# A change to a kernel

A Trainium2 kernel in raw Bass. Each change is traced through the code before it is run; then its result is given, and at the end why.

## The inputs

From the reference program:

~~~python
D_MODEL = 1024
BATCH = 1
SEQ = 256
DEPTH = 2
N_MIXERS = 4
D_FF = 2816
MEM_LEN = 256
X_HEADS = 4
X_HEAD_DIM = 128
X_WIDTH = X_HEADS * X_HEAD_DIM
POOL_WINDOWS = (2, 4, 8, 16)
POOL_GROUPS = len(POOL_WINDOWS)
POOL_GROUP_DIM = D_MODEL // POOL_GROUPS
DIFF_HEAD_DIM = 64
DIFF_HEADS = D_MODEL // (2 * DIFF_HEAD_DIM)
DIFF_QK = DIFF_HEADS * 2 * DIFF_HEAD_DIM
DIFF_V = DIFF_HEADS * 2 * DIFF_HEAD_DIM
Q_BLOCK = 128
MLSTM_HEADS = 4
MLSTM_HEAD_DIM = D_MODEL // MLSTM_HEADS
MLSTM_CONV = 4
MLSTM_CHUNK = 64
GLA_HEADS = 4
GLA_KEY_DIM = D_MODEL // 2 // GLA_HEADS
GLA_VALUE_DIM = D_MODEL // GLA_HEADS
GLA_GATE_RANK = 16
GLA_TAU = 16.0
GLA_CHUNK = 64
NORM_EPS = 1e-6
SUBLN_EPS = 1e-5
POOL_IN = D_MODEL + X_WIDTH
DIFF_IN = 2 * DIFF_QK + DIFF_V + X_WIDTH
MLSTM_IN = 4 * D_MODEL + 2 * MLSTM_HEADS + X_WIDTH
GLA_IN = 2 * GLA_HEADS * GLA_KEY_DIM + 2 * D_MODEL + GLA_GATE_RANK + X_WIDTH
MIX_OUT = D_MODEL + X_WIDTH
DEPTH_2 = 1
N_MEM = 256
NEG_INF = -1e30
def setup_inputs(seed=0):
    out = dict(first_inputs(seed))
    for name, value in second_inputs(seed + 1).items():
        if name != "x":
            out[name + "_2"] = value
    return out
def setup_inputs(seed=0):
    import zlib
    import numpy as np
    out = dict(_drawn_inputs(seed))
    spreads = {}
    factors = {'mem_norm_g': 5.274, 'diff_norm_g': 3.784}
    for name, (base, spread) in spreads.items():
        noise = np.random.default_rng([zlib.crc32(name.encode()), seed]).standard_normal(out[name].shape)
        drawn = base * np.exp(spread * noise) if base else spread * noise
        out[name] = __import__('jax').numpy.asarray(drawn.astype(out[name].dtype))
    for name, factor in factors.items():
        out[name] = (out[name] * factor).astype(out[name].dtype)
    return out
~~~

## The kernel

This version passes the check below. Parts that the changes do not touch are left out, as marked.

~~~python
import math
from contextlib import ExitStack
import numpy as np
import concourse.bass as bass
from concourse import mybir
F32 = mybir.dt.float32
F32R = mybir.dt.float32r
ALU = mybir.AluOpType
ACT = mybir.ActivationFunctionType
AX = mybir.AxisListType
P = 128
D = 1024
S = 256
KT = D // P
D_FF = 2816
MID_TILES = D_FF // P
CHUNK = 2048
POOL_WINDOWS = (2, 4, 8, 16)
RAW = 3
RING = 3
COLS = CHUNK // KT
PAIRS = MID_TILES // 2
MEM_TILE = 0
LAM_INIT = 0.8 - 0.6 * math.exp(-0.3 * 1)
HEADS = 8
# ... lines 26 to 42 left out
def tables():
# ... lines 44 to 76 left out
        lg = np.log(1.0 - 2.0 ** (-5.0 - h))
        d = np.arange(S)[None, :] - p[:, None]
        d = np.where(d >= 0, np.exp(lg * np.maximum(d, 0)), 0.0) * 64 ** -0.5
        decay += [d, d[:, 0:P]]
# ... lines 81 to 89 stand in the diff
        self.chunks = []
        self.bank_reader = []
        self.c = self.e = self.read = self.m = self.y = self.j = self.u = self.aux = 0
# ... lines 93 to 101 left out
        self.acc_taken = None
        self.y_copied = 0
        self.draining = False
        self.acc_j = 0
        self.late_steps = set()
# ... lines 107 to 110 left out
        self.moves, self.move_behind = {}, {}
    def add(self, kind, **k):
        k["kind"] = kind
        self.items.append(k)
        return k
    def chunk(self, kind, source, amid=None, **k):
        self.chunks.append(source)
        item = dict(k, kind=kind, c=self.c, opened=amid is not None)
        if amid:
            self.add("open", chunk=item)
            amid()
        self.items.append(item)
        self.c += 1
        return item
# ... lines 125 to 140 left out
    def prep(self, gain, resid, last_down=None, double=False, wait=False):
        it = self.add("prep", gain=gain, resid=resid, first=self.acts, acts_free=self.acts_users,
                      x_new=self.x_new, y=self.y, y_chunk=self.y_chunk, x_turned=self.x_turned, n=self.stat,
                      double=double, wait=wait)
# ... lines 145 to 149 left out
        self.acc_taken = ("acts_lo", self.acts)
# ... lines 151 to 156 left out
    def mem_prep(self, gain, kts, tiles, source):
        self.add("mem_prep", gain=gain, kts=kts, tiles=tiles, source=source, first=self.mem,
                 users=self.c if source == "mem2" else 0)
        self.mem += len(kts)
    def post_norm(self, gain):
        self.add("post_sums", gain=gain, y=self.y, y_chunk=self.y_chunk, n=self.stat, y_copied=self.y_copied)
        self.y_copied += 4
        self.acc_taken = ("y_copied", self.y_copied)
        self.statistic("y", "y")
    def down(self, source_name, idx, pairs, mid=None):
        for n, (pair, tiles) in enumerate(pairs):
            if n:
                yield
            last = n == len(pairs) - 1
            self.last_down = self.chunk(
                "down", (source_name, idx, "rows", pair), None if last else mid, tiles=tiles, first=(n == 0),
                last=last, mixed=max(self.tile_at[t] for t in tiles), j=self.acc_j, acc_taken=self.acc_taken,
# ... lines 174 to 186 stand in the diff
        self.used("x")
        for t in range(2):
            self.bank_reader.append(("mid_done", 2 * (self.m + p) + t + 1))
# ... lines 190 to 192 left out
    def to_read(self, n):
        for _ in range(n):
            self.read += 1
            self.bank_reader.append(("prod_read", self.read))
# ... lines 197 to 219 stand in the diff
        self.y_chunk = self.c
    def project(self, source, col, dest, at, of="x", mid=None, factors=None):
        self.chunk("cols", (*source, "cols", col), mid, dest=dest, at=at, of=of, e=self.e, factors=factors,
# ... lines 223 to 225 left out
    def project_tokens(self, source, col, dest, at, of="x", mid=None, between=None):
        for k_half in range(2):
            self.chunk("rows_half", (*source, "half", (k_half, col)), mid, e=self.e, k_half=k_half, dest=dest, at=at,
                       of=of, acts=self.acts if of == "x" else self.mem, free=self.bank_free(2))
            self.used(of)
            if between and k_half == 0:
# ... lines 232 to 238 left out
    def ticks(self, groups):
        todo = [[(unit, comp) for unit in group for comp in range(unit["comps"])] for group in groups]
        first, first_u, rest = self.j, self.u, 0
        slot_free, shown = set(), set()
# ... lines 243 to 335 left out
    tiles = dims // P
# ... lines 337 to 342 left out
        self.pl, self.units, self.which = pl, units, which
# ... lines 344 to 387 left out
    def downs(slot, name, idx, pairs, between=None):
# ... lines 389 to 392 left out
    tiles = [MEM_TILE + kt for kt in range(KT)]
# ... lines 394 to 410 left out
    slot = slots(ticks)
# ... lines 412 to 434 left out
    down = pl.down("pool_w_out", 0, pairs_of(4, 5, 0, 1, 2, 3))
# ... lines 436 to 455 left out
    slot = slots(ticks, norms)
    def query(pair, mid=slot):
        pl.project(w, pair * COLS, "q", 2 * pair, mid=mid,
                   factors=[2.0 ** (h + 1) * 64 ** -0.5 for h in (2 * pair, 2 * pair + 1)])
    def key(pair, mid=slot):
# ... lines 461 to 508 left out
    slot = slots(ticks, norms)
    def roped_slot(dest, at, which, read, units=()):
# ... lines 511 to 558 left out
    slot = slots(ticks)
# ... lines 560 to 583 left out
    name, idx, how, at = source
    w = inputs[name][idx]
    if how == "gate_up":
        pair, k_half = at
# ... lines 588 to 590 left out
        k_half, col = at
# ... lines 592 to 598 left out
        out.reshape(4, 32, 2, D)[...] = v
    elif how == "rows":
        v = w[2 * P * at:2 * P * (at + 1)].reshape(2, P, D).transpose(1, 0, 2)
        out.reshape(P, 2, D)[...] = v
    else:
        out.reshape(P, 8, COLS)[...] = w.reshape(8, P, COLS).transpose(1, 0, 2)
def build(nc, A, plan):
    items = plan.items
    N = plan.c
    assert len(plan.chunks) == N
    with ExitStack() as ctx:
        def sb(name, shape, dt=F32):
            return ctx.enter_context(nc.sbuf_tensor(name, shape, dt))
        def sem(name):
            return ctx.enter_context(nc.semaphore(name))
        raw = sb("raw", [P, RAW, CHUNK])
# ... lines 615 to 619 left out
        mix_h = sb("mix_h", [P, 12, S], F32R)
        mix_l = sb("mix_l", [P, 12, S], F32R)
# ... lines 622 to 682 left out
        acc_bank = [ctx.enter_context(nc.psum_tensor(f"acc{b}", [P, 512], F32)) for b in range(4)]
        prod_bank = [ctx.enter_context(nc.psum_tensor(f"prod{b}", [P, 512], F32)) for b in range(2)]
        aux = ctx.enter_context(nc.psum_tensor("aux", [P, 512], F32))
        o_bank = ctx.enter_context(nc.psum_tensor("o_bank", [P, 2, S], F32))
        acc = [b[:] for b in acc_bank]
# ... lines 688 to 690 left out
        raw_loaded = [sem(f"raw_loaded{n}") for n in range(RAW)]
# ... lines 692 to 699 left out
        late_tabs_loaded = sem("late_tabs_loaded")
# ... lines 701 to 705 left out
        lo_done = sem("lo_done")
        chunk_used = sem("chunk_used")
# ... lines 708 to 713 left out
        early_blocks_moved = sem("early_blocks_moved")
        late_blocks_moved = sem("late_blocks_moved")
        mid_hi = sem("mid_hi")
        mid_lo = sem("mid_lo")
# ... lines 718 to 752 left out
        by_name = {"acts_lo": acts_lo, "y_copied": y_copied, "exp_done": exp_done, "decayed": decayed,
                   "max_done": max_done, "hn_scaled": hn_scaled, "roped": roped, "mixed": mixed, "gated": gated,
                   "turned_read": turned_read, "rb_done": rb_done, "mid_lo": mid_lo, "aux_done": aux_done,
                   "prod_read": prod_read, "mid_done": mid_done, "turned": turned, "o_done": o_done}
        def score_at(j):
            if j in plan.late_steps:
                return prod_flat[0]
            return score[j % 2]
        def turned_at(unit):
            return aux[:] if unit["late"] else acc[2]
        def output_at(unit):
            if unit["out_tiles"] == 2 or unit["half"] == 0:
                return o_bank[:].rearrange("p a b -> p (a b)")
            return prod_flat[1] if unit["late_v"] else acc[3]
        def group_bank(it, g):
            return (prod[it["e"] % 2], prod[(it["e"] + 1) % 2], aux[:].rearrange("p (a b) -> p a b", a=2), o_bank)[g]
        def reader(engine, told):
            if told:
                engine.wait_ge(by_name[told[0]], told[1])
# ... lines 772 to 777 stand in the diff
            return slice(k * 512, (k + 1) * 512)
        def tokens(t):
            return slice(t * P, (t + 1) * P)
# ... lines 781 to 791 left out
        def _(sp):
            weights = A["weights"]
            sp.dma_start(vecs[:], A["vecs"]).then_inc(vecs_loaded, 16)
            for c in range(2):
                for k in range(4):
                    if k % 2 == 0:
                        kt = 4 * c + k
                        sp.dma_start(q_t[:, kt:kt + 2], A["x_t"][:, kt:kt + 2]).then_inc(xt_loaded[kt // 2], 16)
                    sp.dma_start(raw[:, c, quarter(k)], weights[c][:, quarter(k)]).then_inc(piece_loaded[c][k], 16)
            for k in range(4):
                sp.dma_start(raw[:, 2, quarter(k)], weights[2][:, quarter(k)]).then_inc(piece_loaded[2][k], 16)
            sp.dma_start(x[:], A["x"]).then_inc(x_loaded, 16)
            sp.dma_start(tabs[:, 0:FIRST_TABLES], A["tabs"][:, 0:FIRST_TABLES]).then_inc(tabs_loaded, 16)
            for c in range(RAW, N):
                sp.wait_ge(lo_done, c - RAW + 1)
                sp.dma_start(raw[:, c % RAW], weights[c]).then_inc(raw_loaded[c % RAW], 16)
                if c in plan.move_behind:
                    m = plan.move_behind[c]
                    sp.wait_ge(blocks_turned, plan.moves[m])
                    sp.wait_ge(mid_lo, m)
                    move_blocks(sp, (0, 1), early_blocks_moved)
            first = items[-1]["x_new"]
            for b in range(4):
                t, cols = piece(b)
                sp.wait_ge(x_new, first + b + 1)
                sp.dma_start(A["out"][:, t, cols], x[:, t, cols]).then_inc(stored, 16)
            sp.wait_ge(stored, 64)
        @block.gpsimd
        def _(pool):
            pool.memset(mem_v[:, 0, 0:512], 0.0).then_inc(ready, 1)
            state = {"own": 0}
            def own(ins):
                ins.then_inc(pool_step, 1)
                state["own"] += 1
                pool.wait_ge(pool_step, state["own"])
            def statistic(it):
# ... lines 828 to 830 left out
                else:
                    pool.wait_ge(squared, plan.squares[n])
# ... lines 833 to 844 left out
            for it in items:
                kind = it["kind"]
                if kind == "stat":
# ... lines 848 to 853 left out
                    if it["n"] == 0:
                        pool.wait_ge(chunk_used, 1)
                        pool.dma_start(tabs[:, FIRST_TABLES:], A["tabs"][:, FIRST_TABLES:]).then_inc(late_tabs_loaded, 16)
# ... lines 857 to 860 left out
                elif kind == "up" and it["k_half"] and it["m"] in plan.moves:
                    pool.wait_ge(blocks_turned, plan.moves[it["m"]])
                    pool.wait_ge(mid_lo, it["m"])
# ... lines 864 to 882 left out
        def _(pe):
# ... lines 884 to 895 left out
            def token_passes(out, slot, a, still_hi, still_lo, first, last):
                wh, wl = w_hi[:, slot, a:a + 512], w_lo[:, slot, a:a + 512]
                pe.matmul(out, still_hi, wh, start=first, stop=False, skip_group_check=True)
                pe.matmul(out, still_hi, wl, start=False, stop=False, skip_group_check=True)
                return pe.matmul(out, still_lo, wh, start=False, stop=last, skip_group_check=True)
# ... lines 901 to 904 left out
            def turn_half(it, h):
                pe.wait_ge(x_new, it["x_new"] + 2 * h + 2)
                for j in range(2):
                    bank = acc[2 * h + j]
                    for i in range(2):
                        kt = 4 * h + 2 * j + i
                        for t in range(2):
                            mm = pe.transpose(bank[:, i * S + t * P:i * S + (t + 1) * P],
                                              x[:, t, kt * P:(kt + 1) * P], ident)
                    mm.then_inc(x_turned, 1)
# ... lines 915 to 917 left out
            def turn_mid(it):
                pe.wait_ge(mid_done, 2 * it["m"] + 2)
                reader(pe, it["aux_reader"])
                for n in range(2):
                    for t in range(2):
                        mm = pe.transpose(aux[:, n * S + t * P:n * S + (t + 1) * P],
                                          mid_tok[it["m"] % 2][:, t, tokens(n)], ident)
                mm.then_inc(aux_done, 1)
            def columns_chunk(it, parts):
# ... lines 927 to 930 left out
                for kt in [kt for part in parts for kt in range(4 * part, 4 * part + 4)]:
                    if seen[it["of"]] < it["acts"]:
                        pe.wait_ge(lo_done_of, it["acts"] if it["of"] == "mem2" else it["acts"] - KT + kt + 1)
                    for half in range(2):
                        mm = column_passes(bank[:, half], slot, kt * COLS + half * P, hi[:, base + kt],
# ... lines 936 to 938 left out
                if 1 in parts:
                    seen[it["of"]] = it["acts"]
                    mm.then_inc(chunk_used, 1)
            def tokens_chunk(it, parts):
                of = it["of"]
                lo_done_of, hi, lo, base = operand(of)
                slot, k_half = it["c"] % RING, it["k_half"]
                for t in parts:
                    if k_half == 0 and it["c"] != 2:
                        reader(pe, it["free"][t])
                    for k in range(4):
                        kt = 4 * k_half + k
# ... lines 951 to 954 left out
                        mm = token_passes(up_bank(it, t), slot, k * 512, hi[:, base + kt, tokens(t)],
                                          lo[:, base + kt, tokens(t)], kt == 0, kt == KT - 1)
                    if t == 0:
                        if k_half:
                            mm.then_inc(half_done, 1)
                        turn_pending()
                if 1 in parts:
# ... lines 962 to 985 stand in the diff
                reader(pe, it["acc_taken"])
                for j in (it["j"] - 2, it["j"] - 1):
                    reader(pe, plan.score_reader.get(j))
# ... lines 989 to 992 left out
            def group_chunk(it):
                pe.wait_ge(acts_lo, it["acts"])
                for g in range(4):
# ... lines 996 to 999 left out
                    for half in range(2):
                        for n in range(2):
                            mm = column_passes(group_bank(it, g)[:, half], it["c"] % RING,
                                               (2 * g + n) * COLS + half * P, acts_h[:, 2 * g + n],
                                               acts_l[:, 2 * g + n], n == 0, n == 1)
                    mm.then_inc(group_done if g < 3 else chunk_used, 1)
                seen["x"] = it["acts"]
            def chunk(it, parts):
                if 0 in parts:
                    if it["c"] >= RAW:
                        pe.wait_ge(lo_done, it["c"] + 1)
                    for told in it["late_readers"]:
                        reader(pe, told)
                    if it["kind"] == "down":
                        if "mid" in it:
                            pe.wait_ge(mid_lo, it["mid"] + 1)
                        else:
                            pe.wait_ge(mixed, it["mixed"])
                        if it["first"]:
                            free_accumulators(it)
                if it["kind"] == "cols":
                    columns_chunk(it, parts)
                elif it["kind"] == "group":
                    group_chunk(it)
                elif it["kind"] == "down":
                    down_chunk(it, parts)
                else:
                    tokens_chunk(it, parts)
            def scores(it):
# ... lines 1029 to 1039 left out
                for t in range(2):
                    for unit, comp, j in it["S"]:
# ... lines 1042 to 1045 left out
                        if unit["table"] == "decay":
                            at, width = ((0, 256), (256, 128))[t]
                            mm = pe.matmul(bank[:, at:at + width], dests[k][r0:r1, kt, t * P:(t + 1) * P],
                                           dests[q][r0:r1, qt, S - width:S], start=True, stop=True)
                        else:
                            at, width = unit["shape"][t]
                            for n in range(unit["tiles"]):
                                mm = pe.matmul(bank[:, at:at + width], dests[q][r0:r1, qt + n, t * P:(t + 1) * P],
                                               dests[k][r0:r1, kt + n, 0:width], start=(n == 0),
                                               stop=(n == unit["tiles"] - 1))
                        if t == 1:
                            mm.then_inc(score_done, 1)
            def turn_weights(it):
# ... lines 1059 to 1068 left out
                for m in range(2):
                    for t, (at, width) in enumerate(unit["shape"]):
                        if m * P < width:
                            mm = pe.transpose(bank[:, out:out + P], p_slots[j % 3][:, at + m * P:at + (m + 1) * P],
                                              ident)
                            out += P
                mm.then_inc(turned, 1)
            def outputs(it):
# ... lines 1077 to 1098 left out
                for n in range(unit["out_tiles"]):
                    for t in range(2):
                        for unit, j in it["V"]:
# ... lines 1102 to 1109 left out
                            mm = pe.matmul(out[:, to], vt[:, 1, c:c + w], src[:, late], start=False, stop=True,
                                           skip_group_check=True)
                            if n == unit["out_tiles"] - 1:
                                mm.then_inc(o_done, 1)
# ... lines 1114 to 1120 left out
            def first_chunk(it):
                for k in range(4):
                    pe.wait_ge(acts_lo, k + 1)
                    piece_ready(0, k)
                    for t in range(2):
                        mm = token_passes(prod_flat[t], 0, k * 512, acts_h[:, k, tokens(t)], acts_l[:, k, tokens(t)],
                                          k == 0, False)
                mm.then_inc(chunk_used, 1)
# ... lines 1129 to 1135 stand in the diff
                    first_chunk(it)
                elif kind == "open":
                    chunk(it["chunk"], (0,))
                elif kind in ("up", "cols", "rows_half", "down", "group"):
                    chunk(it, (1,) if it.get("opened") else (0, 1))
# ... lines 1141 to 1150 stand in the diff
                    elif it["wait"]:
                        pending.extend(((it, 0), (it, 1)))
                    else:
                        turn_half(it, 0)
                        pending.append((it, 1))
                elif kind == "spread":
                    pe.wait_ge(rstd_done, it["stat"])
                    reader(pe, it["aux_reader"])
                    for t in range(2):
                        mm = pe.matmul(aux[:, t * P:(t + 1) * P], rstd[it["slot"]][:, t:t + 1].broadcast_to([P, P]),
                                       ident, start=True, stop=True)
                    mm.then_inc(aux_done, 1)
                elif kind == "tick":
                    tick(it)
                elif kind == "rope":
                    pe.wait_ge(prod_read, it["read"])
                    reader(pe, it["aux_reader"])
                    pe.matmul(aux[:], table("perm_" + it["which"]),
                              dests[it["dest"]][:, it["at"]:it["at"] + 2, :].rearrange("p a b -> p (a b)"),
                              start=True, stop=True).then_inc(aux_done, 1)
                elif kind == "head_turn":
                    pe.wait_ge(hn_scaled, it["scaled"])
                    reader(pe, it["aux_reader"])
                    for h in range(2):
                        for t in range(2):
                            mm = pe.transpose(aux[:, h * S + t * P:h * S + (t + 1) * P], hn_on[:, h, t], ident)
                    mm.then_inc(aux_done, 1)
        @block.scalar
        def _(act):
            state = {"split": 0, "target": RING}
            def split(c):
                act.wait_ge(raw_loaded[c % RAW], 16 * (c // RAW))
                if c >= RING:
                    act.wait_ge(chunk_used, c - RING + 1)
                act.copy(w_hi[:, c % RING], raw[:, c % RAW]).then_inc(hi_done, 1)
            def flush(upto=None):
                upto = state["target"] if upto is None else upto
                while state["split"] < min(upto, N):
                    split(state["split"])
                    state["split"] += 1
            def square(source, b, n):
                t, cols = piece(b)
# ... lines 1193 to 1198 stand in the diff
                    kt = 2 * bank + i
                    act.activation(acts_h[:, kt], acc[bank][:, i * S:(i + 1) * S], ACT.Copy,
                                   scale=gain_col(it["gain"], kt)).then_inc(acts_hi, 1)
            def split_piece(c, k):
                act.wait_ge(piece_loaded[c][k], 16)
                act.copy(w_hi[:, c, quarter(k)], raw[:, c, quarter(k)]).then_inc(hi_done if k == 3 else piece_hi, 1)
# ... lines 1205 to 1207 left out
            for it in items:
                kind = it["kind"]
                if kind in ("open", "hi"):
# ... lines 1211 to 1216 stand in the diff
                            if t:
                                act.wait_ge(chunk_used, it["c"] + 1)
                            else:
                                act.wait_ge(half_done, it["half"])
# ... lines 1221 to 1234 stand in the diff
                                act.wait_ge(chunk_used, it["c"] + 1)
                            else:
                                act.wait_ge(half_done, it["half"])
# ... lines 1238 to 1242 left out
                    elif kind == "group":
                        for g in range(4):
                            if g < 3:
                                act.wait_ge(group_done, g + 1)
                            else:
                                act.wait_ge(chunk_used, it["c"] + 1)
                            for half in range(2):
                                act.activation(mix_h[:, 2 * g + half], group_bank(it, g)[:, half], ACT.Copy,
# ... lines 1251 to 1260 stand in the diff
                        act.activation(acts_h[:, kt], q_t[:, kt], ACT.Copy, scale=gain_col(it["gain"], kt)
                                       ).then_inc(acts_hi, 1)
                        split_piece(kt // 4, kt % 4)
                    for k in range(4):
                        split_piece(2, k)
                    state["split"] = RAW
                    act.wait_ge(x_loaded, 16)
                    for b in range(4):
                        t, cols = piece(b)
                        ins = square(x[:, t, cols], b, 0)
                    ins.then_inc(squared, 1)
                elif kind == "prep":
                    flush(state["target"] - 1)
                    act.wait_ge(chunk_used, it["acts_free"])
                    act.wait_ge(acts_lo, it["first"])
# ... lines 1276 to 1281 left out
                    for b in (2, 3):
                        act.wait_ge(x_new, it["x_new"] + b + 1)
                        t, cols = piece(b)
                        ins = square(x[:, t, cols], b, it["n"])
                        if b == 2 and it["resid"] != "post":
                            flush()
                    ins.then_inc(squared, 1)
                    acts_pair(it, 2)
                    acts_pair(it, 3)
                elif kind == "second_squares":
                    for b in range(4):
                        act.wait_ge(xf_done, b + 1)
                        t, cols = piece(b)
                        ins = square(x[:, t, cols], b, it["n"])
                    ins.then_inc(squared, 1)
                elif kind == "post_sums":
                    flush(state["target"] - 1)
                    for b in range(4):
                        if b < 3:
                            act.wait_ge(acc_done, it["y"] + b - 2)
                        else:
                            act.wait_ge(chunk_used, it["y_chunk"])
                        square(acc[b], b, it["n"]).then_inc(y_squared, 1)
                elif kind == "mem_squares":
                    act.wait_ge(mem_tok_loaded, 16 * (it["which"] + 1))
                    for b in range(4):
                        t, cols = piece(b)
                        ins = square(mem_tok[:, t, cols], b, it["n"])
                    ins.then_inc(squared, 1)
                elif kind == "mem_prep":
                    act.wait_ge(mem_loaded, 16 if it["source"] == "mem" else 32)
                    if it["users"]:
                        act.wait_ge(chunk_used, it["users"])
                    for kt, tile in zip(it["kts"], it["tiles"]):
                        act.activation(mix_h[:, tile], mem_sources[it["source"]][:, kt], ACT.Copy,
                                       scale=gain_col(it["gain"], kt)).then_inc(mem_hi, 1)
# ... lines 1318 to 1320 left out
                elif kind == "tick":
# ... lines 1322 to 1326 left out
                    for unit, comp, j in it["S"]:
# ... lines 1328 to 1332 left out
                        for t, (at, width) in enumerate(unit["shape"]):
                            ins = act.activation(p_slots[j % 3][:, at:at + width], src[:, at:at + width], ACT.Exp,
# ... lines 1335 to 1343 left out
                elif kind == "pool_split":
                    act.wait_ge(chunk_used, it["acts_free"])
                    act.wait_ge(acts_lo, it["first"])
                    for kt in it["kts"]:
                        act.wait_ge(pooled, 4 - kt // 2)
                        act.copy(acts_h[:, kt], pooled_u[:, kt]).then_inc(acts_hi, 1)
                elif kind == "head_sum":
# ... lines 1351 to 1354 left out
                    for t in range(2):
                        ins = act.activation(hn_unread[:, h % 2, t], output_at(it["unit"])[:, tokens(t)], ACT.Square,
                                             accum_out=hn_ss[:, h % 4, t:t + 1])
                    ins.then_inc(hn_squared, 1)
                elif kind == "head_turn":
                    tile = HN_TILE[it["which"]] + 2 * it["pair"]
                    act.wait_ge(aux_done, it["aux"] + 1)
                    out = mix_h[:, tile:tile + 2].rearrange("p a b -> p (a b)")
                    if it["which"] == "diff":
                        act.activation(out, aux[:], ACT.Copy, scale=lam[:, 9:10]).then_inc(mix_hi, 1)
                    else:
                        act.copy(out, aux[:]).then_inc(mix_hi, 1)
# ... lines 1367 to 1370 left out
        def _(dve):
            state = {"split": 0, "target": RING, "own": 0}
            def split(c):
                dve.wait_ge(hi_done, c + 1)
                dve.tensor_tensor(w_lo[:, c % RING], raw[:, c % RAW], w_hi[:, c % RING].bitcast(F32),
                                  ALU.subtract).then_inc(lo_done, 1)
            def split_piece(c, k):
# ... lines 1378 to 1381 left out
                dve.tensor_tensor(w_lo[:, c, quarter(k)], raw[:, c, quarter(k)], w_hi[:, c, quarter(k)].bitcast(F32),
                                  ALU.subtract).then_inc(lo_done if k == 3 else piece_lo, 1)
            def flush(upto=None):
                upto = state["target"] if upto is None else upto
                while state["split"] < min(upto, N):
                    split(state["split"])
                    state["split"] += 1
            def own(ins):
                ins.then_inc(dve_step, 1)
                state["own"] += 1
                dve.wait_ge(dve_step, state["own"])
            def lo_pair(it, bank):
                dve.wait_ge(acts_hi, it["first"] + 2 * bank + 2)
                for i in range(2):
                    kt = 2 * bank + i
# ... lines 1397 to 1402 stand in the diff
                    dve.scalar_tensor_tensor(out=x[:, t, cols], in0=ybuf[:, t, cols], scalar=rstd["y"][:, t:t + 1],
                                             in1=x[:, t, cols], op0=ALU.mult, op1=ALU.add).then_inc(x_new, 1)
                    return
                if b < 3:
                    dve.wait_ge(acc_done, it["y"] + b - 2)
                else:
                    dve.wait_ge(chunk_used, it["y_chunk"])
                dve.scalar_tensor_tensor(out=x[:, t, cols], in0=acc[b], scalar=it["resid"], in1=x[:, t, cols],
                                         op0=ALU.mult, op1=ALU.add).then_inc(x_new, 1)
            def weights(unit, comp, j):
# ... lines 1413 to 1419 left out
                elif unit["out"] != "norm":
                    dve.wait_ge(exp_done, unit["max_n"][comp])
                    own(dve.reciprocal(small[:, j % 3, 6:8], small[:, j % 3, 4:6]))
                    for t, (at, width) in enumerate(unit["shape"]):
                        ins = dve.tensor_scalar(p[:, at:at + width], p[:, at:at + width], small[:, j % 3, 6 + t:7 + t],
                                                None, ALU.mult)
                    ins.then_inc(weights_done, 1)
                elif comp:
                    dve.wait_ge(exp_done, unit["max_n"][comp])
                    first, second = small[:, (j - 1) % 3, 4:6], small[:, j % 3, 4:6]
# ... lines 1430 to 1435 left out
                    for t, (at, width) in enumerate(unit["shape"]):
                        ins = dve.scalar_tensor_tensor(
                            out=p[:, at:at + width], in0=p[:, at:at + width], scalar=small[:, j % 3, 2 + t:3 + t],
                            in1=p_slots[(j - 1) % 3][:, at:at + width], op0=ALU.mult, op1=ALU.add)
                    ins.then_inc(weights_done, 1)
            def tick(it):
                for unit, comp, j in it["F"]:
                    weights(unit, comp, j)
                for unit in it["L"]:
                    dve.wait_ge(o_hi, unit["o_hi"])
                    for n in range(unit["out_tiles"]):
                        dve.tensor_tensor(mix_l[:, unit["tile"] + n], output_at(unit)[:, n * S:(n + 1) * S],
                                          mix_h[:, unit["tile"] + n].bitcast(F32), ALU.subtract).then_inc(mixed, 1)
                for unit, comp, j in it["S"]:
# ... lines 1450 to 1453 left out
                    if unit["shape"] is FULL:
                        dve.tensor_reduce(small[:, j % 3, 0:2], src.rearrange("p (a b) -> p a b", a=2), AX.X, ALU.max,
                                          negate=True).then_inc(max_done, 1)
                    else:
                        for t, (at, width) in enumerate(unit["shape"]):
                            ins = dve.tensor_tensor_reduce(
# ... lines 1460 to 1462 left out
                        ins.then_inc(max_done, 1)
# ... lines 1464 to 1466 left out
            for it in items:
                kind = it["kind"]
                if kind == "open":
                    flush()
# ... lines 1471 to 1485 stand in the diff
                            if it["turned"] and t == 0:
                                dve.wait_ge(aux_done, it["turned"])
                            out, up, gate = mid_tok[m % 2][:, t], up_bank(it, t)[:, S:2 * S], gate_s[:, t]
                            if m in plan.moves:
# ... lines 1490 to 1493 left out
                        if m in plan.moves:
                            dve.wait_ge(mid_done, 2 * m + 2)
                            dve.transpose(mid_blocks, four[:, 1, :]).then_inc(blocks_turned, 1)
                    elif kind == "rows_half" and it["k_half"] and it["dest"] != "rg":
                        dve.wait_ge(rstd_done, it["stat"])
                        for t in range(2):
                            if t:
                                dve.wait_ge(chunk_used, c + 1)
# ... lines 1502 to 1507 left out
                    elif kind == "cols":
                        dve.wait_ge(rb_done, it["rb"])
                        dve.wait_ge(chunk_used, c + 1)
# ... lines 1511 to 1520 left out
                        else:
                            for n in range(2):
                                ins = dve.scalar_tensor_tensor(out=out[:, n], in0=prod[it["e"] % 2][:, n],
                                                               scalar=factors[n], in1=r, op0=ALU.mult, op1=ALU.mult)
                            ins.then_inc(prod_read, 1)
                    elif kind == "group":
                        for g in range(4):
                            for half in range(2):
                                tile = 2 * g + half
                                dve.wait_ge(mix_hi, it["mix_hi"] + 2 * g + 2)
                                dve.scalar_tensor_tensor(
                                    out=mix_l[:, tile], in0=group_bank(it, g)[:, half],
                                    scalar=gain_col("pool_scale", tile), in1=mix_h[:, tile].bitcast(F32),
# ... lines 1534 to 1545 stand in the diff
                        dve.scalar_tensor_tensor(out=acts_l[:, kt], in0=q_t[:, kt], scalar=gain_col(it["gain"], kt),
                                                 in1=acts_h[:, kt].bitcast(F32), op0=ALU.mult, op1=ALU.subtract
                                                 ).then_inc(acts_lo, 1)
                        split_piece(kt // 4, kt % 4)
                    for k in range(4):
                        split_piece(2, k)
                    state["split"] = RAW
# ... lines 1553 to 1574 left out
                elif kind == "post_sums":
                    dve.wait_ge(gain_row_loaded, 16 * (it["row"] + 1))
                    for b in range(4):
                        t, cols = piece(b)
                        dve.wait_ge(y_squared, it["y_copied"] + b + 1)
                        dve.tensor_tensor(ybuf[:, t, cols], acc[b], grow[:, cols], ALU.mult).then_inc(y_copied, 1)
                    dve.wait_ge(y_copied, it["y_copied"] + 4)
                elif kind == "mem_prep":
                    for n, (kt, tile) in enumerate(zip(it["kts"], it["tiles"])):
                        dve.wait_ge(mem_hi, it["first"] + n + 1)
                        dve.scalar_tensor_tensor(out=mix_l[:, tile], in0=mem_sources[it["source"]][:, kt],
                                                 scalar=gain_col(it["gain"], kt), in1=mix_h[:, tile].bitcast(F32),
                                                 op0=ALU.mult, op1=ALU.subtract).then_inc(mem_lo, 1)
                elif kind == "scale_x":
                    dve.wait_ge(xf_done, 4)
                    dve.wait_ge(rstd_done, it["stat"])
                    for t in range(2):
                        ins = dve.tensor_scalar(x[:, t], x[:, t], rstd["one"][:, t:t + 1], None, ALU.mult)
                    own(ins)
                elif kind == "store":
                    dve.wait_ge(rstd_done, plan.stat)
# ... lines 1596 to 1667 left out
                    tile = HN_TILE[it["which"]] + 2 * it["pair"]
# ... lines 1669 to 1677 left out
    plan.score_reader, plan.squares = {}, {}
# ... lines 1679 to 1688 left out
    for it in plan.items:
        kind = it["kind"]
# ... lines 1691 to 1777 left out
        if kind in ("up", "rows_half"):
# ... lines 1779 to 1788 left out
        if kind in ("cols", "rows_half", "group", "up"):
            it["late_readers"], late_readers = late_readers, []
    assert n["mixed"] == plan.mixed
def kernel(**inputs):
# ... lines 1793 to 1795 left out
    plan = make_plan()
    number(plan)
    weights = np.empty((plan.c, P, CHUNK), np.float32)
    for n, source in enumerate(plan.chunks):
# ... lines 1800 to 1808 left out
    rows = np.stack([gains[name] for name in ("final_norm_g", "g_post_mix", "g_post_cross", "g_post_ffn")])
    rows = np.ascontiguousarray(np.broadcast_to(rows[:, None, :], (4, P, D)))
# ... lines 1811 to 1816 left out
    A = {k: nc.dram_tensor(f"in_{k}_dram", a.shape, F32, kind="ExternalInput").ap() for k, a in arrays.items()}
    A["out"] = nc.dram_tensor("out_dram", (P, 2, D), F32, kind="ExternalOutput").ap()
# ... lines 1819 to 1822 left out
~~~

## The check

Each version is built for the chip and then run in the instruction-level simulator with its race detector on. The run must end, and the outputs must be finite and agree with the reference within bounds. A version can fail by a data race, a semaphore race, a deadlock, NaN or inf, wrong values, a read of memory that it has not written, or a refusal by the build. The simulator fills memory that was never written with NaN and refuses most reads of bytes that still belong to an earlier tile.

## Change 1, to the kernel above

~~~diff
--- before.py
+++ after.py
@@ -81,9 +81,9 @@
     put("decay", np.concatenate(decay, 1))
     return t
 def by_blocks(m):
-    return m >= PAIRS and m % PAIRS < PAIRS - 1
+    return m >= 4
 def mid_tile(m):
-    return 8 + 2 * (m % 2) if m < PAIRS else 6 + 2 * (m % 3)
+    return 8 + 2 * (m % 2)
 class Plan:
     def __init__(self):
         self.items = []
@@ -174,13 +174,19 @@
                 turn=None)
         self.y += 3
         self.y_chunk = self.c
+    def turn_mid(self, m):
+        self.add("turn_mid", m=m, aux=self.aux)
+        self.aux += 1
     def up(self, source, p):
         for k_half in range(2):
             self.chunk("up", (*source, "gate_up", (p, k_half)), k_half=k_half, e=self.e, m=self.m + p, of="x",
                        acts=self.acts, free=self.bank_free(2))
-            if k_half == 0 and p and not by_blocks(self.m + p - 1):
-                self.add("turn_mid", m=self.m + p - 1, aux=self.aux)
-                self.aux += 1
+            m = self.m + p - 1
+            if p and not by_blocks(m):
+                if m == 1:
+                    self.turn_mid(k_half)
+                elif m and k_half == 0:
+                    self.turn_mid(m)
         if by_blocks(self.m + p):
             self.moves[self.m + p] = len(self.moves) + 1
             self.move_behind[self.c - 1 + 2 + RAW] = self.m + p
@@ -197,23 +203,19 @@
         self.e += n
     def ffn_down(self, source, p):
         m = self.m + p
-        item = self.chunk("down", (*source, "block_rows" if by_blocks(m) else "rows", p), tiles=[mid_tile(m), mid_tile(m) + 1],
-                          first=(p == 0), last=(p == PAIRS - 1), mid=m, j=self.acc_j, acc_taken=self.acc_taken,
-                          turn=None, turn_mid=None)
-        if p == PAIRS - 2:
-            item["turn_mid"] = self.add("turn_mid", m=m + 1, aux=self.aux)
-            self.aux += 1
+        item = self.chunk("down", (*source, "block_rows" if by_blocks(m) else "rows", p), first=(p == 0),
+                          last=(p == PAIRS - 1), mid=m, j=self.acc_j, acc_taken=self.acc_taken, turn=None,
+                          moved=m + 1 if p == PAIRS - 2 else None)
         return item
     def ffn(self, up, down, idx, between=()):
         between = list(between)
-        lag = 2 if by_blocks(self.m) else 1
         for p in range(PAIRS):
             self.up((up, idx), p)
-            if p >= lag:
-                self.ffn_down((down, idx), p - lag)
+            if p >= 2:
+                self.ffn_down((down, idx), p - 2)
             if between and p >= 2:
                 between.pop(0)()
-        for p in range(PAIRS - lag, PAIRS):
+        for p in range(PAIRS - 2, PAIRS):
             self.last_down = self.ffn_down((down, idx), p)
         self.m += PAIRS
         self.y += 3
@@ -772,6 +774,9 @@
         def up_bank(it, t):
             return acc[2 + t] if it["c"] in (2, 3) else prod_flat[(it["e"] + t) % 2]
         moved = mid_moved_to.rearrange("p (a t n j) -> p n t a j", a=4, t=2, n=2)
+        def mid_parts(m):
+            tile = mid_tile(m)
+            return [mix[:, tile:tile + 2] for mix in (mix_h, mix_l)]
         def in_blocks(ap):
             return ap.rearrange("p (t a j) -> p t a j", t=2, a=4)
         def quarter(k):
@@ -962,24 +967,26 @@
                     if k_half:
                         seen[of] = it["acts"]
                     mm.then_inc(chunk_used, 1)
+            def down_tiles(it):
+                if "mid" in it:
+                    return [(part_h, part_l) for part_h, part_l in zip(*[[part[:, n] for n in range(2)]
+                                                                         for part in mid_parts(it["mid"])])]
+                return [(mix_h[:, tile], mix_l[:, tile]) for tile in it["tiles"]]
             def down_chunk(it, parts):
                 slot = it["c"] % RING
                 for b in [b for part in parts for b in (2 * part, 2 * part + 1)]:
                     t = b % 2
                     if b == 2 and it["first"]:
                         free_late_accumulators(it)
-                    if b == 2 and it["c"] == 4:
+                    if b == 2 and it["c"] == 6:
                         pe.wait_ge(mid_done, 4)
-                    for n, tile in enumerate(it["tiles"]):
-                        mm = token_passes(acc[b], slot, n * D + 512 * (b // 2), mix_h[:, tile, tokens(t)],
-                                          mix_l[:, tile, tokens(t)], it["first"] and n == 0, it["last"] and n == 1)
+                    for n, (high, low) in enumerate(down_tiles(it)):
+                        mm = token_passes(acc[b], slot, n * D + 512 * (b // 2), high[:, tokens(t)], low[:, tokens(t)],
+                                          it["first"] and n == 0, it["last"] and n == 1)
                     if it["last"] and b < 3:
                         mm.then_inc(acc_done, 1)
                     if b == 3:
                         mm.then_inc(chunk_used, 1)
-                    if b == 1 and it.get("turn_mid"):
-                        turn_mid(it["turn_mid"])
-                        turned_early.add(it["turn_mid"]["m"])
                     if b == 2 and it["turn"]:
                         turn_half(it["turn"], 0)
             def free_accumulators(it):
@@ -1129,7 +1136,6 @@
             pe.wait_ge(ready, 1)
             for _ in range(6):
                 pe.matmul(aux[:, 0:S], mem_v[:, 0, 0:P], mem_v[:, 0, S:2 * S], start=True, stop=True)
-            turned_early = set()
             for it in items:
                 kind = it["kind"]
                 if kind == "up" and it["c"] == 0:
@@ -1141,10 +1147,7 @@
                 elif kind == "turn_mid":
                     if it["m"] == 0:
                         pe.wait_ge(tabs_loaded, 16)
-                    elif it["m"] == PAIRS - 1:
-                        pe.wait_ge(late_tabs_loaded, 16)
-                    if it["m"] not in turned_early:
-                        turn_mid(it)
+                    turn_mid(it)
                 elif kind == "prep":
                     if it["resid"] != "post":
                         pending.append((it, 1))
@@ -1193,6 +1196,12 @@
                 if b == 0 and n >= 2:
                     act.wait_ge(rstd_done, n - 1)
                 return act.activation(unread[b], source, ACT.Square, accum_out=ss[n % 2][:, t, b // 2:b // 2 + 1])
+            def moved_high(m):
+                act.wait_ge(early_blocks_moved, 128 * plan.moves[m])
+                act.wait_ge(late_blocks_moved, 128 * plan.moves[m])
+                for n in range(2):
+                    ins = act.copy(in_blocks(mid_parts(m)[0][:, n]), moved[:, n])
+                ins.then_inc(mid_hi, 1)
             def acts_pair(it, bank):
                 act.wait_ge(x_turned, it["x_turned"] + bank + 1)
                 for i in range(2):
@@ -1211,6 +1220,8 @@
                     flush()
                 elif kind in ("up", "cols", "rows_half", "down", "group"):
                     flush()
+                    if kind == "down" and it.get("moved") is not None:
+                        moved_high(it["moved"])
                     if kind == "rows_half" and it["k_half"] and it["dest"] == "rg":
                         act.wait_ge(rstd_done, it["stat"])
                         for t in range(2):
@@ -1221,14 +1232,8 @@
                             act.activation(rg[:, t], prod_flat[(it["e"] + t) % 2], ACT.Silu,
                                            scale=rstd["x"][:, t:t + 1]).then_inc(gated, 1)
                     elif kind == "up" and it["k_half"]:
-                        m = it["m"] - 1
-                        if m in plan.moves:
-                            tile = mid_tile(m)
-                            act.wait_ge(early_blocks_moved, 128 * plan.moves[m])
-                            act.wait_ge(late_blocks_moved, 128 * plan.moves[m])
-                            for n in range(2):
-                                ins = act.copy(in_blocks(mix_h[:, tile + n]), moved[:, n])
-                            ins.then_inc(mid_hi, 1)
+                        if it["m"] - 1 in plan.moves:
+                            moved_high(it["m"] - 1)
                         act.wait_ge(rstd_done, it["stat"])
                         for t in range(2):
                             if t:
@@ -1251,10 +1256,8 @@
                                                scale=gain_col("pool_scale", 2 * g + half)).then_inc(mix_hi, 1)
                     state["target"] = it["c"] + 1 + RING
                 elif kind == "turn_mid":
-                    m = it["m"]
-                    tile = mid_tile(m)
                     act.wait_ge(aux_done, it["aux"] + 1)
-                    act.copy(mix_h[:, tile:tile + 2].rearrange("p a b -> p (a b)"), aux[:]).then_inc(mid_hi, 1)
+                    act.copy(mid_parts(it["m"])[0].rearrange("p a b -> p (a b)"), aux[:]).then_inc(mid_hi, 1)
                 elif kind == "first_prep":
                     for kt in range(KT):
                         act.wait_ge(xt_loaded[kt // 2], 16)
@@ -1397,6 +1400,13 @@
                     dve.scalar_tensor_tensor(out=acts_l[:, kt], in0=acc[bank][:, i * S:(i + 1) * S],
                                              scalar=gain_col(it["gain"], kt), in1=acts_h[:, kt].bitcast(F32),
                                              op0=ALU.mult, op1=ALU.subtract).then_inc(acts_lo, 1)
+            def moved_low(m):
+                high, low = mid_parts(m)
+                dve.wait_ge(mid_hi, m + 1)
+                for n in range(2):
+                    ins = dve.tensor_tensor(in_blocks(low[:, n]), moved[:, n], in_blocks(high[:, n].bitcast(F32)),
+                                            ALU.subtract)
+                ins.then_inc(mid_lo, 1)
             def add_piece(it, b):
                 t, cols = piece(b)
                 if it["resid"] == "post":
@@ -1471,15 +1481,12 @@
                 elif kind in ("up", "cols", "rows_half", "down", "group"):
                     flush(state["target"] - 1 if kind == "down" and it["turn"] else None)
                     c = it["c"]
+                    if kind == "down" and it.get("moved") is not None:
+                        moved_low(it["moved"])
                     if kind == "up" and it["k_half"]:
                         m = it["m"]
                         if m - 1 in plan.moves:
-                            tile = mid_tile(m - 1)
-                            dve.wait_ge(mid_hi, m)
-                            for n in range(2):
-                                ins = dve.tensor_tensor(in_blocks(mix_l[:, tile + n]), moved[:, n],
-                                                        in_blocks(mix_h[:, tile + n].bitcast(F32)), ALU.subtract)
-                            ins.then_inc(mid_lo, 1)
+                            moved_low(m - 1)
                         dve.wait_ge(rstd_done, it["stat"])
                         for t in range(2):
                             dve.wait_ge(silu_done, 2 * m + t + 1)
@@ -1534,12 +1541,9 @@
                                     op0=ALU.mult, op1=ALU.subtract).then_inc(mixed, 1)
                     state["target"] = c + 1 + RING
                 elif kind == "turn_mid":
-                    m = it["m"]
-                    tile = mid_tile(m)
-                    dve.wait_ge(mid_hi, m + 1)
-                    dve.tensor_tensor(mix_l[:, tile:tile + 2].rearrange("p a b -> p (a b)"), aux[:],
-                                      mix_h[:, tile:tile + 2].bitcast(F32).rearrange("p a b -> p (a b)"),
-                                      ALU.subtract).then_inc(mid_lo, 1)
+                    high, low = [part.rearrange("p a b -> p (a b)") for part in mid_parts(it["m"])]
+                    dve.wait_ge(mid_hi, it["m"] + 1)
+                    dve.tensor_tensor(low, aux[:], high.bitcast(F32), ALU.subtract).then_inc(mid_lo, 1)
                 elif kind == "first_prep":
                     for kt in range(KT):
                         dve.wait_ge(acts_hi, kt + 1)
~~~

### Trace

1. Hunks in order.
- `by_blocks`: in the first two feed-forwards mids 4..21 move by blocks, formerly 11..20. `mid_tile`: tiles 8/10 by parity everywhere.
- `up`: `turn_mid` only for mids 0..3, with 0 and 1 placed in pair 2's two halves. `moves` and `move_behind` now cover every mid from 4 on.
- `ffn_down`: the early turn goes and `moved=m+1` is set at p=9. `ffn`: lag 2 everywhere.
- `mid_parts`: views of mix_h and mix_l.
- PE `down_tiles`, the `mid_done` wait moves from c==4 to c==6, and `turned_early` and one `late_tabs_loaded` wait go.
- ACT `moved_high` in down and up; DVE `moved_low` likewise; both `turn_mid` bodies rewritten over the views.
- The SP and Pool code is not in the diff.

2. Operands. PAIRS = 22//2 = 11, so the mids of the first two feed-forwards are 0..10 and 11..21. `mid_parts(m)` gives `mix[:, tile:tile+2]`, shape [128, 2, 256], with tile 8 or 10 inside 12. `high[:, tokens(t)]` is [128, 128], as before. The copies and subtractions keep their engines and dtypes. The shapes close.

3. First trips of the first feed-forward. Chunks: up0 = 0,1; up1 = 2,3; up2 = 4,5; down0 = 6; up3 = 7,8; down1 = 9. In `up`, p=2 gives m=1, so `self.turn_mid(k_half)` adds mid 0 after chunk 4 and mid 1 after chunk 5. p=3 adds mid 2, p=4 adds mid 3, and mid 4 goes by blocks. mid_hi and mid_lo thus rise in the order 0, 1, 2, 3, 4.
Is acc[2]/acc[3] free for down0? `up_bank` uses them for chunks 2 and 3 (mid 1), and chunk 6 waits `pe.wait_ge(mid_done, 4)` at b == 2, which covers both token halves of mids 0 and 1. That closes.
The `late_tabs_loaded` wait belonged to mid 10's turn. `turn_mid` transposes with `ident`, and the first turn still waits `tabs_loaded`; mid 10 no longer turns on PE.

4. Two tile pairs with lag 2: does writing mid m-1 catch down of m-3 still reading? At pair p, the up chunks are c0, c0+1 and down(p-3) is c0-1. At chunk c0+1 ACT runs `flush()` with target c0+4. Its split of c0+3 waits `chunk_used >= c0+1`, so chunk c0 and, because matmuls complete in program order, down(p-3) are finished. `moved_high(m-1)` follows that flush, and `moved_low` waits for mid_hi. A middle trip is therefore ordered.

5. The last mid, first feed-forward. Relative chunks: up10 = 28,29; down8 = 30; down9 = 31; down10 = 32. `moved_high(10)` stands in the down9 item, after a flush with target 34. The split of 33 waits for chunk 30, which is down8, the last reader of tile 8. Ordered.
Who moves the blocks? `self.move_behind[self.c - 1 + 2 + RAW]` gives 29+5 = 34, two chunks into the following phase. SP at c=34 waits lo_done for chunk 31, which is split before ACT and DVE reach down9's moved work. SP then waits blocks_turned and mid_lo >= 10 and calls `move_blocks(sp, (0, 1), early_blocks_moved)`. No cycle appears.

6. The last mid, taken here as the second feed-forward's m=21. The closing items carry x_new and "store". The lines placing them (560 to 583) are left out. With mix, cross and feed-forward in order and a final norm, the last down is chunk N-1. Then down10 = N-1, down9 = N-2, down8 = N-3, and up10 = N-5, N-4.
When `by_blocks` of this last mid is evaluated, `self.c - 1` = N-4, so the key is N-4+5 = N+1.
SP's loop is `for c in range(RAW, N)`, whose last value is N-1. The test `if c in plan.move_behind` never meets N+1. After the loop SP goes straight to `sp.wait_ge(x_new, first + b + 1)`. Early blocks of the last mid are never issued by SP.

7. Did the old plan have this? Its last moved mid was the one before the last. Up9's second chunk is N-7, so the key is N-2, inside the range. The old `m % PAIRS < PAIRS - 1` left the last mid to the PE turn. The new `m >= 4` removes that turn.

8. Could the count be met otherwise? `plan.moves[21]` = 18. `moved_high(21)` waits `early_blocks_moved >= 128 * 18` = 2304. The visited keys cover every moved mid but the last; with 21 taken as the last that is 17 moves, so SP supplies 17*128 = 2176, taking the old waits' 128 per move. Pool's branch for `it["m"] in plan.moves` has its remaining lines left out. The paired `late_blocks_moved` wait points to Pool supplying the other half, with the early semaphore served by the printed SP call. Nothing in the diff adds an early mover for the last mid.

9. Follow it through, with m=21 taken as the last mid. ACT reaches down9 and stops on the early wait, so mid_hi stays 21. DVE stops in `moved_low(21)` at `dve.wait_ge(mid_hi, 22)`. PE's down10 waits `mid_lo >= 22` and never issues, so `chunk_used` never reaches N. The final adds never raise x_new, and SP waits on x_new for ever. Every schedule ends there.

10. Another place at the tail: at down9 ACT's flush is capped by N. Its last split N-1 waits only `chunk_used >= N-3`, which leaves down8 (chunk N-3) uncovered, though down8 reads the tiles that the last `moved_high` writes. Were the early blocks moved, that would be a possible race. As it stands the write is never reached, because ACT stops on the wait in front of it.

11. Weighing. The earlier trips are ordered by flush and chunk_used. Buffers behind `mid_moved_to` and `four` are declared in lines left out, so their first-block use stays unsettled. The certain fault is the move keyed at N+1, outside SP's range; the tail tile reuse lies behind it. The forecast is a hang near the last two down chunks, with ACT waiting on early_blocks_moved.

Verdict before the run: it deadlocks (chance of passing: 5 in 100).

### Result

The version failed with a data race.

~~~text
RaceCondition: Single-core race (core 0)
READ(mix_h) without proper synchronization with prior op WRITE(mix_h) which is Activation instruction #192, but this READ is only synchronized with Activation instructions through #191.
Prior Instruction I-10218 : ACT TensorCopy wait:S[late_blocks_moved]>=896 out=[dt.float32r@mix_h_set+2048:[[3072, 128], [1, 256]]] in=[dt.float32@four_set+1536:[[2048, 128], [64, 2], [128, 4], [1, 32]]] 
Current Instruction I-12173 : DVE TensorTensor wait:S[mid_hi]>=11 out=[dt.float32r@mix_l_set+2048:[[3072, 128], [1, 256]]] in=[dt.float32@four_set+1536:[[2048, 128], [64, 2], [128, 4], [1, 32]], dt.float32@mix_h_set+2048:[[3072, 128], [1, 256]]] op=AluOpType.subtract 
~~~

## Trying a fix

The reader waits mid_hi>=11 and the ACT copy late_blocks_moved>=896 = 128*7: both are mid 10, tile 8. The change calls moved_high(10) in down9 (`moved=m+1`) and, since `by_blocks` now covers 10, again in the m=11 up through `it["m"] - 1 in plan.moves`. The first call raises mid_hi to 11, so the second moved_low(10) does not wait for the second copy: ACT #192, ordered only through #191. A repair must move mid 10 once; skipping pair 0 in both engines keeps the down9 place. The same tail handling has two more slips. The last mid's key N+1 likely escapes SP's loop, so leftover keys are served after it. ACT's flush, capped at N, does not cover down8, so moved_high needs chunk_used >= c.

~~~diff
--- before.py
+++ after.py
@@ -816,4 +816,10 @@
                     sp.wait_ge(mid_lo, m)
                     move_blocks(sp, (0, 1), early_blocks_moved)
+            for c in sorted(plan.move_behind):
+                if c >= N:
+                    m = plan.move_behind[c]
+                    sp.wait_ge(blocks_turned, plan.moves[m])
+                    sp.wait_ge(mid_lo, m)
+                    move_blocks(sp, (0, 1), early_blocks_moved)
             first = items[-1]["x_new"]
             for b in range(4):
@@ -1222,4 +1228,5 @@
                     flush()
                     if kind == "down" and it.get("moved") is not None:
+                        act.wait_ge(chunk_used, it["c"])
                         moved_high(it["moved"])
                     if kind == "rows_half" and it["k_half"] and it["dest"] == "rg":
@@ -1233,5 +1240,5 @@
                                            scale=rstd["x"][:, t:t + 1]).then_inc(gated, 1)
                     elif kind == "up" and it["k_half"]:
-                        if it["m"] - 1 in plan.moves:
+                        if it["m"] % PAIRS and it["m"] - 1 in plan.moves:
                             moved_high(it["m"] - 1)
                         act.wait_ge(rstd_done, it["stat"])
@@ -1486,5 +1493,5 @@
                     if kind == "up" and it["k_half"]:
                         m = it["m"]
-                        if m - 1 in plan.moves:
+                        if m % PAIRS and m - 1 in plan.moves:
                             moved_low(m - 1)
                         dve.wait_ge(rstd_done, it["stat"])
~~~

Mid 10 now raises mid_hi and mid_lo once, so each wait for m+1 names its own copy. SP serves the last move after its last load; its waits, on blocks_turned and mid_lo, are met in up10 before down9 needs the blocks. The chunk_used wait asks only for down8, which depends on the mid two before the moved one. The left-out buffer aliases and numbering remain a risk at the tail, but the first feed-forward already ran this pattern. Chance of passing: 84 in 100.

The patched version passed the check.

The run confirms the four hunks together (not run on a chip). Dropping the pair-0 repeat in both engines cures the reported race; the two tail hunks were never tested alone. Their premise, that down10 is chunk N-1, is a guess at left-out lines, only partly marked with "likely". The chunk_used wait adds order at each down9, already given by the flush in the first feed-forward. No part of the change is given up, and the printed code shows no further place to mend.

## Why change 1 failed

The deciding rule is that a wait for at least a count covers a write only if the count cannot be reached without the increment that follows that write. Here the waits are for `m + 1`, so they fit only while each mid raises the semaphore once. It comes from the code and the message; the Trainium skill's overview says that engines synchronize only through semaphores. Before change 1, `by_blocks(10)` was false, so the test at pair 0 skipped it.

A chip would be exposed too (not run): the surplus increments let `moved_low(11)` pass at 12 before mid 11 is copied, and let `pe.wait_ge(mid_lo, it["mid"] + 1)` pass one mid early.

The trace in hindsight. Step 4 claimed the middle trips were ordered but never put p = 0 of the second feed-forward into `if it["m"] - 1 in plan.moves`, and nor did step 5, which placed `moved_high(10)` at down9. Counting mid_hi increments per mid would have shown two for mid 10.

Step 9's "mid_hi stays 21" is therefore false: the surplus makes it 22, so DVE and PE can pass their waits there, and its claims that down10 never issues and that `chunk_used` never reaches N fall with it. Step 11's "The earlier trips are ordered by flush and chunk_used" is false too, because the repeated `moved_low(10)` is ordered by neither. Its "The certain fault" goes too far as well, since step 6 places the last down at N-1 without the lines that would show it.

ACT would still block at the last mid's `early_blocks_moved` wait, so a hang likely stood behind the race (not run). Steps 6 to 8 likely found a real fault in the last mid's key N+1, and step 10's tile reuse was likely real as well, given where the last downs stand; the patched version provides for both. Ranking the hang as met first overlooked a race near the start of the second feed-forward.

To carry over. When a change adds a second place that handles an item chosen by index minus one, run the first trip of every later phase and count each semaphore's increments per item, since one surplus increment that the later counts do not allow for can let those waits pass too early.
